# Two-block transformer forward pass with delta-rule, windowed and memory attention

A Trainium2 kernel in Tile, and a series of changes to it. Each change is traced through the code, then its result is given.

The kernel runs a first block and then a second block over 512 tokens of width 1024, with features or tokens on the 128 partitions. Weights stream through `chunk`, which splits them into a high and a low part, so that `gemm_f` and `gemm_t` build each product from three matmuls per k tile in PSUM. In the first block, the q, k and v projections feed a chunked delta rule: `keys`, `values`, `key_grams` and `query_grams` prepare operands, a blockwise inverse builds `Us`, and `scan` carries the state. Generators in `g.bg` advance by `g.tick`, and `g.later` defers a call by a number of ticks, so the Python order of those calls fixes which write precedes which read. Tile pools give out the slots, and Tile adds the semaphores that keep each dependency in that order.

## The inputs

The reference program's inputs, by name, type and shape:

~~~text
x: float32 [1, 512, 1024]
norm_w: float32 [1, 1024]
w_in: float32 [1, 1024, 9224]
conv_w: float32 [1, 4, 1, 1536]
dn_a_log: float32 [1, 4]
dn_dt_bias: float32 [1, 4]
dn_norm_w: float32 [1, 128]
q_norm_w: float32 [1, 3, 128]
k_norm_w: float32 [1, 3, 128]
w_branch_dn: float32 [1, 512, 1024]
w_branch_swa: float32 [1, 512, 1024]
w_out: float32 [1, 1024, 1024]
mem_2: float32 [1, 256, 1024]
ffn1_norm_2: float32 [2, 1024]
ffn1_w_in_2: float32 [2, 1024, 5632]
ffn1_w_out_2: float32 [2, 2816, 1024]
mix_norm_2: float32 [2, 1024]
w_mix_in_2: float32 [2, 1024, 1696]
mla_q_norm_2: float32 [2, 256]
mla_w_uq_2: float32 [2, 256, 768]
mla_kv_norm_2: float32 [2, 128]
mla_w_ukv_2: float32 [2, 128, 1024]
mla_q_gain_2: float32 [2, 96]
mla_k_gain_2: float32 [2, 96]
swa_q_gain_2: float32 [2, 64]
swa_k_gain_2: float32 [2, 64]
swa_sink_2: float32 [2, 4]
na_q_gain_2: float32 [2, 64]
na_k_gain_2: float32 [2, 64]
na_rel_bias_2: float32 [2, 4, 15, 31]
grp_out_gain_2: float32 [2, 1024]
w_mix_out_2: float32 [2, 1024, 1024]
mem_norm_x_2: float32 [2, 1024]
mem_norm_m_2: float32 [2, 1024]
mem_w_q_2: float32 [2, 1024, 256]
mem_w_kv_2: float32 [2, 1024, 512]
mem_q_gain_2: float32 [2, 64]
mem_k_gain_2: float32 [2, 64]
mem_w_o_2: float32 [2, 256, 1024]
ffn2_norm_2: float32 [2, 1024]
ffn2_w_in_2: float32 [2, 1024, 5632]
ffn2_w_out_2: float32 [2, 2816, 1024]
block_norm_2: float32 [2, 1024]
~~~

## The kernel

This version passes the check below. Parts that the changes do not touch are left out, as marked.

~~~python
from contextlib import ExitStack
import numpy as np
import concourse.bass as bass
import concourse.tile as tile
from concourse import mybir
F32 = mybir.dt.float32
F32R = mybir.dt.float32r
BF16 = mybir.dt.bfloat16
AF = mybir.ActivationFunctionType
OP = mybir.AluOpType
AX = mybir.AxisListType
T = 512
D = 1024
KD = D // 128
L2 = 2
FF = 2816
NFF = FF // 128
HFF = NFF // 2
EPS = 1e-6
NEG = -1e30
CH = 2176
def _cols(v, n):
    return np.ascontiguousarray(v.reshape(n, 128).T)
def _ktile(w):
    k, c = w.shape
    return np.ascontiguousarray(w.reshape(k // 128, 128, c).transpose(1, 0, 2)).reshape(128, -1)
def _chunks(w, width):
    return np.stack([_ktile(w[:, i:i + width]) for i in range(0, w.shape[1], width)])
class Packer:
    def __init__(self):
        self.parts, self.at, self.n = [], {}, 0
    def add(self, name, a):
        a = np.asarray(a, np.float32).reshape(128, -1)
        self.at[name] = (self.n, a.shape[1])
        self.parts.append(a)
        self.n += a.shape[1]
    def array(self):
        return np.ascontiguousarray(np.concatenate(self.parts, axis=1))
def _rows(v):
    v = np.asarray(v, np.float32).reshape(1, -1)
    return np.broadcast_to(v, (128, v.shape[1]))
def _rope_tables(theta):
    inv = np.float32(1) / (np.float32(theta) ** (np.arange(0, 32, 2, dtype=np.float32) / np.float32(32)))
    if theta == 500000.0:
        inv = np.float32(theta) ** (-np.arange(0, 32, 2, dtype=np.float32) / np.float32(32))
    ang = np.arange(T, dtype=np.float32)[:, None] * inv[None, :]
    return np.cos(ang).astype(np.float32), np.sin(ang).astype(np.float32)
# ... lines 48 to 73 left out
MASKS = {"maskT": 0, "M1": 1, "M1T": 2, "M2": 3, "M4": 4, "M8": 5, "M16": 6, "M32": 7}
# ... lines 75 to 95 left out
def prep(I):
    I = {k: np.asarray(v) for k, v in I.items()}
    A = {}
# ... lines 99 to 125 left out
    p.add("alog", _rows(np.tile(I["dn_a_log"][0], 4)))
    p.add("dt", _rows(np.tile(I["dn_dt_bias"][0], 4)))
# ... lines 128 to 189 left out
    A = {k: np.ascontiguousarray(v, np.float32) for k, v in A.items()}
    return A, (P0.at, P1.at, P2.at)
class Prog:
    def __init__(self, ctx, tc, A, at, O):
        self.tc, self.nc, self.A, self.at, self.O = tc, tc.nc, A, at, O
        P = lambda n, b, **k: ctx.enter_context(tc.tile_pool(name=n, bufs=b, **k))
# ... lines 196 to 205 left out
        PS = bass.MemoryType.PSUM
# ... lines 207 to 210 left out
    def start(self):
        self.cst = self.const("cst", self.at[0])
        self.ident = self.c("ident")
        self.ones = self.c("ones")
        self.half = self.p_c.tile([128, 1], F32, name="half")
        self.nc.vector.memset(self.half, -0.5)
    def later(self, n, fn, *a):
        self.due.append((self.clock + n, len(self.due), fn, a))
    def tick(self, steps=1):
        self.clock += 1
        while True:
            run = [d for d in self.due if d[0] <= self.clock]
            if not run:
                break
            d = min(run, key=lambda d: d[0])
            self.due.remove(d)
            d[2](*d[3])
        for _ in range(steps):
            self.step()
    def step(self):
        while self.bg:
            try:
                next(self.bg[0])
                return True
            except StopIteration:
                self.bg.pop(0)
        return False
    def flush(self):
        while self.due:
            self.tick(0)
        while self.step():
            pass
    def const(self, name, at, tag=None):
        n = self.A[name].shape[1]
        t = self.p_c.tile([128, n], F32, name=name, tag=tag or name)
        self.nc.sync.dma_start(t, self.A[name])
        return t, at
    def c(self, name, src=None):
        t, at = src or self.cst
        o, n = at[name]
        return t[:, o:o + n]
    def b(self, dt=F32):
        return self.p_b.tile([128, 512], dt, name="b", tag="b")
    def p(self):
        return self.p_p.tile([128, 768], F32, name="p", tag="p")
    def pt(self):
        return self.p_pt.tile([128, 768], F32, name="pt", tag="pt")
    def x4(self, dt=F32R):
        return self.p_x.tile([128, 4, 512], dt, name="x", tag="x")
    def h(self, dt=F32):
        return self.p_h.tile([128, 4, 512], dt, name="h", tag="h")
    def acc(self):
        return self.q_acc.tile([128, 512], F32, name="acc", tag="acc")
    def ss(self):
        return self.q_s.tile([128, 512], F32, name="ss", tag="ss")
    def st(self):
        return self.q_t.tile([128, 512], F32, name="st", tag="st")
    def small(self, n=32):
        assert n <= 32
        return self.p_s.tile([128, 32], F32, name="s", tag="s", bufs=20)[:, :n]
    def chunk(self, ap, parts=1, low=None):
# ... lines 272 to 274 left out
        h = self.p_w.tile([128, CH], F32R, name="wh", tag="wh")
        l = self.p_w.tile([128, CH], F32R, name="wl", tag="wl")
        for o in range(0, n, CH // 2):
            m = min(CH // 2, n - o)
            r = self.p_raw.tile([128, CH // 2], F32, name="raw", tag="raw")
# ... lines 280 to 285 left out
        return h[:, :n], l[:, :n]
    def chunk3(self, ap, k, parts=1, low=None):
        h, l = self.chunk(ap, parts, low)
        return h.rearrange("p (k c) -> p k c", k=k), l.rearrange("p (k c) -> p k c", k=k)
    def split(self, src, hi, lo, scale=None):
# ... lines 291 to 294 left out
        else:
            nc.scalar.activation(hi, src, AF.Copy, scale=scale)
            nc.vector.scalar_tensor_tensor(lo, src, scale, hi.bitcast(F32), op0=OP.mult, op1=OP.subtract)
    def gemm_f(self, ps, wh, wl, c0, c1, x, first=True, last=True):
        mm = self.nc.tensor.matmul
        n = len(x)
        for k, (xh, xl) in enumerate(x):
            a, b = wh[:, k, c0:c1], wl[:, k, c0:c1]
            mm(ps, a, xh, start=first and k == 0, stop=False)
            mm(ps, a, xl, start=False, stop=False)
            mm(ps, b, xh, start=False, stop=last and k == n - 1)
    def gemm_f2(self, pa, pb, wh, wl, c0, x, late=1):
        mm = self.nc.tensor.matmul
        n = len(x)
        for ks in (range(n - late), range(n - late, n)):
            for ps, c in ((pa, c0), (pb, c0 + 128)):
                for k in ks:
# ... lines 312 to 314 left out
                    mm(ps, b, x[k][0], start=False, stop=k == n - 1, skip_group_check=True)
    def gemm_t(self, ps, x, sel, wh, wl, c0, c1, ks=None):
        mm = self.nc.tensor.matmul
        n = len(x)
        part = dict(skip_group_check=True) if ks else {}
        for k in ks or range(n):
            a, b = sel(x[k][0]), sel(x[k][1])
            mm(ps, a, wh[:, k, c0:c1], start=k == 0, stop=False, **part)
            mm(ps, a, wl[:, k, c0:c1], start=False, stop=False, **part)
            mm(ps, b, wh[:, k, c0:c1], start=False, stop=k == n - 1, **part)
    def turn(self, ps, src, n=4):
        for i in range(n):
            self.nc.tensor.transpose(ps[:, i * 128:(i + 1) * 128], src(i), self.ident)
    def rsqrt(self, out, ms, scale, eps=EPS):
        n = ms.shape[1]
        self.nc.vector.tensor_scalar(out, ms, scale, eps, op0=OP.mult, op1=OP.add)
        self.nc.gpsimd.tensor_tensor(out, out, self.half.to_broadcast([128, n]), op=OP.pow)
    def norm_split(self, xt, gain, out=None, n=T, parts_first=False):
        return Norm(self, xt, gain, out, n, parts_first)
    def col_sums(self, acc, sels):
        ps = self.st()
        for i, s in enumerate(sels):
            self.nc.tensor.matmul(ps[:, i:i + 1], s(acc), self.ones[:, 0:1], start=True, stop=True)
        return ps[:, :len(sels)]
    def row_ps(self, cols):
        ps = self.ss()
        for i in range(4):
            self.nc.tensor.matmul(ps[:, i * 128:(i + 1) * 128], cols[:, i:i + 1].to_broadcast([128, 128]),
                                  self.ident, start=True, stop=True)
        return ps
    def row(self, cols, R=None):
        ps = self.row_ps(cols)
        if R is None:
            R = self.p_r.tile([128, 512], F32, name="R", tag="R")
        self.nc.scalar.activation(R, ps, AF.Copy)
        return R
    def piped(self, items, lag=2):
        n = len(items)
        for i in range(n + lag + 1):
            for stage, j in ((1, i - lag), (0, i), (2, i - lag - 1)):
                if 0 <= j < n:
                    items[j][stage]()
            yield
    def pipe(self, items, lag=2, steps=1):
        for _ in self.piped(items, lag):
            self.tick(steps)
class Norm:
    def __init__(self, g, xt, gain, out=None, n=T, parts_first=False):
        self.g, self.acc, self.parts, self.n = g, None, [], n
        for k in range(KD):
            if out is None and k % 4 == 0:
                hi, lo = g.x4(), g.x4()
            xh, xl = out[k] if out else (hi[:, k % 4], lo[:, k % 4])
            g.split(xt(k), xh, xl, gain[:, k:k + 1])
            self.parts.append((xh, xl))
            if not parts_first:
                self.acc = self.add(self.acc, xt(k), None)
# ... lines 372 to 375 left out
    def add(self, acc, x, scale, engine=None):
# ... lines 377 to 382 left out
        if acc is None:
            return sq
        (engine or nc.gpsimd).tensor_tensor(acc, acc, sq, op=OP.add)
        return acc
    def cols(self, extra=()):
        if self._rc is None:
            g = self.g
            sels = [nat(i) for i in range(self.n // 128)] + list(extra)
            self._rc = g.p_s.tile([128, 8], F32, name="rc", tag="rc", bufs=3)[:, :len(sels)]
            g.rsqrt(self._rc, g.col_sums(self.acc, sels), 1.0 / D)
        return self._rc
    def row(self):
        if self._R is None:
            self._R = self.g.row(self.cols())
        return self._R
def nat(i):
    return lambda t: t[:, i * 128:(i + 1) * 128]
def mod4(r):
    return lambda t: t[:, r:T:4]
def by_col(t):
    return t.rearrange("p (r c) -> p c r", r=8)
def bc(col, n):
    return col[:, :, None].to_broadcast([128, col.shape[1], n])
def tview(xt):
    return lambda k: xt[k // 4][:, k % 4]
def hs(h):
    return slice(h * 128, (h + 1) * 128)
def v3(t):
    return t.rearrange("p (h i) -> p h i", h=4)
def first_block(g):
    nc, A = g.nc, g.A
    xt = [g.h(), g.h()]
    X = tview(xt)
    g.start()
    nc.sync.dma_start(X(0), A["x"][0])
    wba = g.chunk3(A["w_ba"], 8)
    for k in range(1, KD):
        nc.sync.dma_start(X(k), A["x"][k])
    norm = g.norm_split(X, g.c("norm_w"), parts_first=True)
    nw = g.chunk3(A["w_qkv"][2], 8, 1, nc.gpsimd)
    x = norm.parts
    c1 = g.const("c1", g.at[1], tag="c12")
    C = lambda n: g.c(n, c1)
    cb = g.p_c.tile([128, 8, 128], BF16, name="cb", tag="cbt")
    for i in range(2):
        t = g.p()[:, :512]
        nc.sync.dma_start(t, A["cb"][:, i * 512:(i + 1) * 512])
        nc.vector.tensor_copy(cb[:, i * 4:i * 4 + 4], v3(t))
    CB = lambda n: cb[:, MASKS[n]][:, None].to_broadcast([128, 4, 128])
    identb = g.p_c.tile([128, 128], BF16, name="identb")
    nc.vector.tensor_copy(identb, g.ident)
    psba = g.acc()
    g.gemm_f(psba, *wba, 0, 128, x)
    col = g.p_s.tile([128, 12, 16], F32, name="col", bufs=1)
    cv = lambda i: col[:, i]
    c4 = lambda i: col[:, i].rearrange("p (t h) -> p t h", t=4)
    BETA, SP, T1, T2, EA, GG, EGC, EGS, RK, RQ, RKB, FK = range(12)
    cp = lambda i, p: col[:, i, p * 4:p * 4 + 4]
    def rates():
        rc = norm.cols([mod4(i) for i in range(4)])
        R = norm.row()
        ba = g.b()
        nc.vector.tensor_tensor(ba[:8], psba[:8], R[:8], op=OP.mult)
        g.later(1, rates2, ba)
# ... lines 447 to 468 left out
    conv = C("conv").rearrange("p (m j) -> p m j", m=12)
    qkv, sums = {}, {}
    def conv_tile(ps, which, h):
        m = which * 4 + h
        xp = g.p()
        nc.gpsimd.memset(xp[:, 0:3], 0.0)
        nc.vector.tensor_tensor(xp[:, 3:515], ps, norm.row(), op=OP.mult)
        y = g.b()
        nc.scalar.activation(y, xp[:, 0:512], AF.Copy, scale=conv[:, m, 0:1])
        for i in range(1, 4):
            nc.vector.scalar_tensor_tensor(y, xp[:, i:i + 512], conv[:, m, i:i + 1], y, op0=OP.mult, op1=OP.add)
        o = qkv[which][:, h]
        nc.scalar.activation(o, y, AF.Silu)
        if which < 2:
            sq = g.b()
            nc.scalar.activation(sq, o, AF.Square)
            g.later(2, sum_tile, which, h, sq)
    def sum_tile(which, h, sq):
        if h == 0:
            sums[which] = g.st()
        for p in range(4):
            nc.tensor.matmul(sums[which][:, p * 4 + h:p * 4 + h + 1], sq[:, hs(p)], g.ones[:, 0:1], start=True, stop=True)
        if h == 3:
            s = sums.pop(which)
            if which == 1:
                g.rsqrt(cv(RK), s[:, :16], 1.0)
                nc.vector.tensor_tensor(cv(RKB), cv(RK), cv(BETA), op=OP.mult)
                g.bg.append(keys())
            else:
                g.rsqrt(cv(RQ), s[:, :16], 128.0, EPS * 128.0)
    S = {}
    egl = g.p_s.tile([128, 4, 2, 4], F32, name="egl", bufs=1)
    dts = {}
    def keys():
        k4 = qkv[1]
        decays()
        S["kb"] = kb4 = g.h()
        for h in range(4):
            psb, psk = g.ss(), g.ss()
            for dst, src in ((psb, RKB), (psk, RK)):
                for p in range(4):
                    nc.tensor.matmul(dst[:, hs(p)], col[:, src, p * 4 + h:p * 4 + h + 1].to_broadcast([128, 128]), g.ident, start=True, stop=True)
            nc.vector.tensor_tensor(kb4[:, h], k4[:, h], psb, op=OP.mult)
            nc.vector.tensor_tensor(k4[:, h], k4[:, h], psk, op=OP.mult)
            yield
        S["kbg"], S["kdec"] = g.h(), g.h()
        for p in range(4):
            ps = g.st()
            g.turn(ps, lambda h: k4[:, h, hs(p)])
            nc.vector.tensor_tensor(v3(S["kbg"][:, p]), v3(ps), bc(cp(FK, p), 128), op=OP.mult)
            nc.vector.tensor_tensor(v3(S["kdec"][:, p]), v3(ps), bc(cp(EGS, p), 128), op=OP.mult)
            yield
    def values():
        S["vb"] = g.h()
        for p in range(4):
            ps = g.st()
            g.turn(ps, lambda h: qkv[2][:, h, hs(p)])
            nc.vector.tensor_tensor(v3(S["vb"][:, p]), v3(ps), bc(cp(BETA, p), 128), op=OP.mult)
            yield
    def decay(p):
        G = g.b()
        nc.gpsimd.tensor_tensor(v3(G), C("tri")[:, None].to_broadcast([128, 4, 128]), bc(cp(GG, p), 128), op=OP.mult)
        return G
    def between(p):
        G = decay(p)
        yield
        ps = g.ss()
        nc.tensor.matmul(ps, C("suf"), G, start=True, stop=False)
        nc.tensor.matmul(v3(ps), identb, CB("maskT"), start=False, stop=True)
        dts[p] = g.b()
        nc.scalar.activation(dts[p], ps, AF.Exp)
    def gram(name, p, rhs):
        if name not in S:
            S[name] = g.h()
        ps = g.ss()
        for h in range(4):
            nc.tensor.matmul(ps[:, hs(h)], qkv[1][:, h, hs(p)], rhs[:, h, hs(p)], start=True, stop=True)
        nc.vector.tensor_tensor(S[name][:, p], ps, dts[p], op=OP.mult)
    def key_grams():
        for p in range(4):
            yield from between(p)
            yield
            gram("N", p, S["kb"])
        S.pop("kb")
    def query_grams():
        S["qe"] = g.h()
        G = decay(0)
        for p in range(4):
            yield
            ps, eg = g.ss(), g.b()
            nc.tensor.matmul(ps, g.ones, G, start=True, stop=True)
            nc.scalar.activation(eg, ps, AF.Exp)
            nc.gpsimd.tensor_copy(egl[:, p], v3(eg)[:, :, 63:128:64].rearrange("p h c -> p c h"))
            nc.vector.tensor_tensor(S["qe"][:, :, hs(p)], qkv[0][:, :, hs(p)], v3(eg), op=OP.mult)
            if p < 3:
                G = decay(p + 1)
            yield
            gram("at", p, qkv[0])
            dts.pop(p)
        qkv.clear()
    for n, which in enumerate((1, 2, 0)):
        qkv[which] = g.h()
        for half in range(2):
            wh, wl = nw if n == 0 and half == 0 else g.chunk3(A["w_qkv"][which * 2 + half], 8, 1, nc.gpsimd)
            for j in range(2):
                ps = g.acc()
                g.gemm_f(ps, wh, wl, j * 128, j * 128 + 128, x)
                if n == 0 and half == 0 and j == 0:
                    rates()
                conv_tile(ps, which, half * 2 + j)
                g.tick(2 if n < 2 else 5)
        if which == 2:
            g.bg += [values(), key_grams()]
    while g.step():
        pass
    rc, R = norm.cols(), norm.row()
    g.bg.append(query_grams())
    idb = g.ident[:, None].to_broadcast([128, 4, 128])
    Ts, Us = {}, {}
    N4 = S.pop("N")
    T4 = g.h()
    for p in range(4):
        N = N4[:, p]
        Ts[p], Us[p] = T4[:, p], g.b()
        ps = g.st()
        g.turn(ps, lambda h: N[:, hs(h)])
        nc.vector.tensor_tensor(v3(Ts[p]), v3(ps), CB("M1"), op=OP.mult)
        nc.vector.tensor_tensor(v3(Ts[p]), v3(Ts[p]), idb, op=OP.add)
        nc.gpsimd.tensor_tensor(v3(Us[p]), v3(N), CB("M1T"), op=OP.mult)
        nc.gpsimd.tensor_tensor(v3(Us[p]), v3(Us[p]), idb, op=OP.add)
    Xs = {}
    def part(t, b, i):
        return t.rearrange("p (h n two b) -> p h n two b", h=4, two=2, b=b)[:, :, :, i]
    def packed(ps, b):
        return ps[:, :256].rearrange("p (h n b) -> p h n b", h=4, b=b)
    def inv_mm(ps, lhsT, rhs):
        for h in range(4):
            nc.tensor.matmul(ps[:, h], lhsT[:, hs(h)], rhs[:, h], start=True, stop=True)
    def inv_x(p, b):
        ps = packed(g.ss(), b)
        inv_mm(ps, N4[:, p], part(Ts[p], b, 0))
        Xs[p] = g.p()[:, :512]
        nc.gpsimd.memset(Xs[p], 0.0)
        m = cb[:, MASKS[f"M{b}"]].rearrange("p (n two b) -> p n two b", two=2, b=b)[:, :, 0]
        nc.vector.tensor_tensor(part(Xs[p], b, 0), ps, m[:, None].to_broadcast([128, 4, 64 // b, b]), op=OP.mult)
    def inv_tu(p, b):
        X = Xs.pop(p)
        if b < 32:
            pst = packed(g.acc(), b)
            inv_mm(pst, Us[p], part(X, b, 0))
            t = part(Ts[p], b, 0)
            nc.vector.tensor_tensor(t, t, pst, op=OP.add)
        psu = packed(g.st(), b)
        u = part(Us[p], b, 1)
        inv_mm(psu, X, u)
        nc.vector.tensor_tensor(u, u, psu, op=OP.add)
    seq = [(b, p) for b in (2, 4, 8, 16, 32) for p in range(4)]
    for i in range(len(seq) + 2):
        if i < len(seq):
            inv_x(seq[i][1], seq[i][0])
        if i >= 2:
            inv_tu(seq[i - 2][1], seq[i - 2][0])
        g.tick()
    g.flush()
    nw4 = g.h()
    for p in range(4):
        ps = g.ss()
        for h in range(4):
            nc.tensor.matmul(ps[:, hs(h)], S["kbg"][:, p, hs(h)], Us[p][:, hs(h)], start=True, stop=True)
        nc.scalar.activation(nw4[:, p], ps, AF.Copy, scale=-1.0)
    S.pop("kbg")
    z4, dnT = g.h(), g.h()
    dng = C("dng")
    def scan():
        St = None
        for p in range(4):
            U = Us.pop(p)
            psv = g.ss()
            for h in range(4):
                nc.tensor.matmul(psv[:, hs(h)], U[:, hs(h)], S["vb"][:, p, hs(h)], start=h == 0, stop=False, skip_group_check=True)
            pso = g.st()
            vn = g.pt()[:, :512]
            for c in range(2):
                r = slice(c * 64, c * 64 + 64)
                tk = slice(p * 128 + c * 64, p * 128 + c * 64 + 64)
                hc = lambda h: slice(h * 128 + c * 64, h * 128 + c * 64 + 64)
                first, last = p == 0 and c == 0, p == 3 and c == 1
                if not first:
                    for h in range(4):
                        nc.tensor.matmul(psv[r, hs(h)], nw4[:, p, hc(h)], St[:, hs(h)], start=False, stop=True, skip_group_check=True)
                nc.scalar.activation(vn[r], psv[r], AF.Copy)
                if not last:
                    Sn = g.p()[:, :512]
                    if not first:
                        nc.gpsimd.tensor_tensor(v3(Sn), v3(St), bc(egl[:, p, c], 128), op=OP.mult)
                if not first:
                    for h in range(4):
                        nc.tensor.matmul(pso[r, hs(h)], S["qe"][:, h, tk], St[:, hs(h)], start=h == 0, stop=False, skip_group_check=True)
                yield
                if not last:
                    pss = g.ss()
                    for h in range(4):
                        nc.tensor.matmul(pss[:, hs(h)], S["kdec"][r, p, hs(h)], vn[r, hs(h)], start=True, stop=True)
                    if first:
                        nc.vector.tensor_copy(Sn, pss)
                    else:
                        nc.vector.tensor_tensor(Sn, Sn, pss, op=OP.add)
                    St = Sn
                for h in range(4):
                    nc.tensor.matmul(pso[r, hs(h)], S["at"][r, p, hc(h)], vn[r, hs(h)], start=first and h == 0, stop=True, skip_group_check=True)
                yield
            sq = g.b()
            nc.scalar.activation(sq, pso, AF.Square)
            ms, f = g.small(8), g.small(4)
            rq = cp(RQ, p)
            nc.vector.reduce_sum(ms[:, 0:4], v3(sq), axis=AX.X)
            nc.vector.tensor_tensor(ms[:, 4:8], rq, rq, op=OP.mult)
            nc.vector.tensor_tensor(ms[:, 0:4], ms[:, 0:4], ms[:, 4:8], op=OP.mult)
            g.rsqrt(f, ms[:, 0:4], 1.0 / 128)
            nc.vector.tensor_tensor(f, f, rq, op=OP.mult)
            o = g.b()
            nc.vector.tensor_tensor(v3(o), v3(pso), bc(f, 128), op=OP.mult)
            nc.gpsimd.tensor_tensor(o, o, z4[:, p], op=OP.mult)
            g.later(4, finish, p, o)
    def finish(p, o):
        ps = g.st()
        g.turn(ps, lambda h: o[:, hs(h)])
        nc.scalar.activation(dnT[:, :, hs(p)], v3(ps), AF.Copy)
    for half in range(2):
        wh, wl = g.chunk3(A["w_dnz"][half], 8)
        for p in range(4):
            ps = g.acc()
            g.gemm_t(ps[:, :256], x, nat(p), wh, wl, 0, 256)
            z = z4[:, p, half * 256:half * 256 + 256]
            nc.scalar.activation(z, ps[:, :256], AF.Silu, scale=rc[:, p:p + 1])
            zv = z.rearrange("p (h d) -> p h d", h=2)
            nc.gpsimd.tensor_tensor(zv, zv, dng[:, None].to_broadcast([128, 2, 128]), op=OP.mult)
            if half == 0 and p == 0:
                g.bg.append(scan())
            g.tick()
    zs4 = g.h()
    for half in range(2):
        wh, wl = g.chunk3(A["w_swz"][half], 8)
        for j in range(2):
            ps = g.acc()
            g.gemm_f(ps, wh, wl, hs(j).start, hs(j).stop, x)
            z = zs4[:, half * 2 + j]
            nc.vector.tensor_tensor(z, ps, R, op=OP.mult)
            nc.scalar.activation(z, z, AF.Silu)
            g.tick(2)
    swT = g.h()
    def attn_first(hd, q4, k4, v4):
        sc = 128 ** -0.5
        mask = C("mask")
        pso = g.ss()
        for r in range(4):
            s0, s1 = g.ss(), g.ss()
            nc.tensor.matmul(s0, q4[:, 0, hs(r)], k4[:, 0], start=True, stop=True)
            for i in (1, 2):
                nc.tensor.matmul(s1[:, hs(i - 1)], q4[:, i, hs(r)], k4[:, i, hs(r)], start=True, stop=True)
            P = g.p()
            m = g.small(6)
            nc.vector.tensor_tensor_reduce(P[:, :512], s0, mask[:, (3 - r) * 128:(7 - r) * 128], -sc, 3e38, OP.add, OP.min, m[:, 0:1])
            nc.vector.tensor_tensor_reduce(P[:, 512:], s1[:, :256], mask[:, 896:1152], -sc, m[:, 0:1], OP.add, OP.min, m[:, 1:2])
            nc.scalar.activation(P, P, AF.Exp, scale=-1.0, bias=m[:, 1:2], accum_out=m[:, 2:3])
            nc.vector.reciprocal(m[:, 3:4], m[:, 2:3])
            nc.vector.tensor_scalar(P, P, m[:, 3:4], None, op0=OP.mult)
            yield
            t0, t1 = g.st(), g.st()
            PT = g.pt()
            g.turn(t0, lambda i: P[:, hs(i)])
            g.turn(t1, lambda i: P[:, hs(4 + i)], 2)
            nc.scalar.activation(PT[:, :512], t0, AF.Copy)
            nc.vector.tensor_copy(PT[:, 512:], t1[:, :256])
            yield
            for i in range(6):
                v = v4[:, i, 0:128] if i < 4 else v4[:, r, hs(i - 3)]
                nc.tensor.matmul(pso[:, hs(r)], v, PT[:, hs(i)], start=i == 0, stop=i == 5)
        nat_r = lambda t: t.rearrange("p (l r) -> p r l", r=4)
        nc.vector.tensor_tensor(nat_r(swT[:, hd]), pso.rearrange("p (r l) -> p r l", r=4), nat_r(zs4[:, hd]), op=OP.mult)
        yield
    gain = {0: C("qg").rearrange("p (g d) -> p g d", g=3), 1: C("kg").rearrange("p (g d) -> p g d", g=3)}
    cos, sin = C("cos").rearrange("p (r d) -> p r d", r=4), C("sin").rearrange("p (r d) -> p r d", r=4)
    heads = {}
    def prepare(ys, blocks, qk):
        n = len(qk)
        ms, f = g.small(4 * n), g.small(4 * n)
        y4 = lambda t: t.rearrange("p (r b d) -> p r b d", r=2, b=2)
# ... lines 757 to 762 left out
        for r in range(4):
            for jj, j in enumerate(qk):
                i = blocks[j][1]
                y = y4(ys[r // 2])[:, r % 2, j]
                nc.vector.scalar_tensor_tensor(y, y, f[:, r * n + jj:r * n + jj + 1], gain[i // 3][:, i % 3], op0=OP.mult, op1=OP.mult)
        for i in range(2):
            y = y4(ys[i])[:, :, qk[0]:qk[-1] + 1]
            co = cos[:, 2 * i:2 * i + 2, None].to_broadcast([128, 2, n, 32])
            si = sin[:, 2 * i:2 * i + 2, None].to_broadcast([128, 2, n, 32])
            tv = g.b()[:, :64 * n].rearrange("p (r b d) -> p r b d", r=2, b=n)
            nc.gpsimd.tensor_tensor(tv[..., 0:16], y[..., 16:32], si[..., 0:16], op=OP.mult)
            nc.gpsimd.tensor_tensor(tv[..., 16:32], y[..., 0:16], si[..., 16:32], op=OP.mult)
            nc.gpsimd.tensor_tensor(y[..., 0:32], y[..., 0:32], co, op=OP.mult)
            nc.gpsimd.tensor_tensor(y[..., 0:32], y[..., 0:32], tv, op=OP.add)
    def place(ys, blocks, qk):
        for j in qk:
            hd, i = blocks[j]
            ps = g.st()
            g.turn(ps, lambda r: ys[r // 2].rearrange("p (r b d) -> p r b d", r=2, b=2)[:, r % 2, j])
            nc.scalar.activation(heads[hd][i // 3][:, i % 3], ps, AF.Copy)
    for ci in range(18):
        wh, wl = g.chunk3(A["w_swa"][ci], 8)
        blocks = [divmod(2 * ci + j, 9) for j in range(2)]
        for hd, i in blocks:
# ... lines 787 to 790 left out
        for r in range(4):
            ps = g.acc()
            g.gemm_t(ps[:, :256], x, mod4(r), wh, wl, 0, 256)
            if qk:
                c = slice(qk[0] * 128, qk[-1] * 128 + 128)
                y = ys[r // 2].rearrange("p (r n) -> p r n", r=2)[:, r % 2]
                nc.scalar.activation(y[:, c], ps[:, c], AF.Copy, scale=rc[:, 4 + r:5 + r])
            for j, (hd, i) in enumerate(blocks):
                if i >= 6:
                    nc.scalar.activation(heads[hd][2][:, r, hs(i - 6)], ps[:, hs(j)], AF.Copy, scale=rc[:, 4 + r:5 + r])
            g.tick()
        if qk:
            prepare(ys, blocks, qk)
            g.later(4, place, ys, blocks, qk)
        for hd, i in blocks:
            if i == 8:
                g.bg.append(attn_first(hd, *heads[hd]))
    parts = {}
    def branch(i, src):
        hi, lo = g.h(F32R), g.h(F32R)
        for k in range(4):
            g.split(src[:, k], hi[:, k], lo[:, k])
        parts[i] = [(hi[:, k], lo[:, k]) for k in range(4)]
    sig = []
    for m in range(8):
        wh, wl = g.chunk3(A["w_gate"][m], 8)
        for j in range(2):
            ps = g.acc()
            g.gemm_f(ps, wh, wl, j * 128, j * 128 + 128, x)
            k = 2 * m + j
            if k % 4 == 0:
                sig.append(g.h())
            s = sig[k // 4][:, k % 4]
            nc.vector.tensor_tensor(s, ps, R, op=OP.mult)
# ... lines 825 to 827 left out
            if k == 13:
                branch(1, swT)
            g.tick(2)
    g.flush()
    merged = []
    for half in range(2):
        wd = g.chunk3(A["w_bdn"][half], 4)
        ws = g.chunk3(A["w_bsw"][half], 4)
        for j in range(4):
            m = half * 4 + j
            pd, pw = g.acc(), g.ss()
            g.gemm_f(pd, *wd, j * 128, j * 128 + 128, parts[0])
            g.gemm_f(pw, *ws, j * 128, j * 128 + 128, parts[1])
            a, b = g.b(), g.b()
            nc.vector.tensor_tensor(a, pd, sig[m // 4][:, m % 4], op=OP.mult)
            nc.vector.tensor_tensor(b, pw, sig[2 + m // 4][:, m % 4], op=OP.mult)
            nc.gpsimd.tensor_tensor(a, a, b, op=OP.add)
            if j == 0:
                hi, lo = g.x4(), g.x4()
            mh, ml = hi[:, j], lo[:, j]
            g.split(a, mh, ml)
            merged.append((mh, ml))
    xt = [g.h(), g.h()]
    X = tview(xt)
    for k in range(KD):
        nc.sync.dma_start(X(k), A["x"][k])
    for m in range(4):
        wh, wl = g.chunk3(A["w_out"][m], 8)
        pa, pb = g.acc(), g.acc()
        g.gemm_f2(pa, pb, wh, wl, 0, merged, 2 if m == 0 else 1)
        for j, ps in enumerate((pa, pb)):
            k = 2 * m + j
            nc.vector.tensor_tensor(X(k), X(k), ps, op=OP.add)
    return xt
def ffn(g, name, l, xt, x, row):
    nc, A = g.nc, g.A
    X = tview(xt)
    wa, wb = A[f"{name}_a{l}"], A[f"{name}_b{l}"]
    for half in range(2):
        hh, hl = [g.h(F32R) for _ in range(3)], [g.h(F32R) for _ in range(3)]
        hv = [(hh[f // 4][:, f % 4], hl[f // 4][:, f % 4]) for f in range(HFF)]
        for f in range(HFF):
            wh, wl = g.chunk3(wa[half * HFF + f], 8)
            pg, pu = g.acc(), g.acc()
            g.gemm_f2(pg, pu, wh, wl, 0, x) if half == 0 and f == 0 else (
                g.gemm_f(pg, wh, wl, 0, 128, x), g.gemm_f(pu, wh, wl, 128, 256, x))
            R = row()
            s, t = g.b(), g.b()
            nc.vector.tensor_tensor(s, pg, R, op=OP.mult)
            nc.scalar.activation(s, s, AF.Silu)
            nc.vector.tensor_tensor(t, pu, R, op=OP.mult)
            nc.vector.tensor_tensor(t, t, s, op=OP.mult)
            g.split(t, *hv[f])
            g.tick()
        for d in range(KD):
            wh, wl = g.chunk3(wb[half * KD + d], HFF)
            ps = g.ss()
            g.gemm_f(ps, wh, wl, 0, 128, hv)
            nc.vector.scalar_tensor_tensor(X(d), ps, 0.5, X(d), op0=OP.mult, op1=OP.add)
            g.tick()
class Attn:
    def __init__(self, g, nh, d, qT, kT, v, o, window=None, bias=None, sink=None, done=None, by_head=False, per=1):
        self.g, self.nh, self.d, self.qT, self.kT, self.v, self.o = g, nh, d, qT, kT, v, o
        self.window, self.bias, self.sink, self.done, self.by_head = window, bias, sink, done, by_head
        self.st, self.per, self.step = {}, per, nh // per
    def items(self):
        order = [(h, i) for h in range(self.nh) for i in range(4)] if self.by_head else [(i, h) for i in range(4) for h in range(self.nh // self.per)]
        return [tuple((lambda f, a=a, b=b: (lambda: f(a, b)))(f) for f in (self.scores, self.turn, self.values)) for a, b in order]
    def tile_head(self, a, b):
        return (b, a) if self.by_head else (a, b)
    def scores(self, a, b):
# ... lines 899 to 918 left out
        P = g.p()
# ... lines 920 to 930 left out
    def turn(self, a, b):
        g, nc = self.g, self.g.nc
        i, h = self.tile_head(a, b)
        lo, hi = self.window(i)
        n = (hi - lo) * self.per
        P = self.st.pop((a, b))
        t = g.st()
        g.turn(t, lambda k: P[:, hs(k)], n)
        PT = g.pt()
        if self.per > 1:
            nc.vector.tensor_copy(PT[:, :n * 128], t[:, :n * 128])
        else:
            nc.scalar.activation(PT[:, :n * 128], t[:, :n * 128], AF.Copy)
        self.st[a, b] = PT
    def values(self, a, b):
        g, nc = self.g, self.g.nc
        i, h = self.tile_head(a, b)
        n_in, d = 4 if self.by_head else self.nh, self.d
        lo, hi = self.window(i)
        PT = self.st.pop((a, b))
        if b == 0:
            self.pso = g.acc()
        n = hi - lo
        for j in range(self.per):
            c, hj = (b + j * self.step) * d, h + j * self.step
            for k in range(n):
                nc.tensor.matmul(self.pso[:, c:c + d], PT[:, hs(j * n + k)], self.v(lo + k, hj), start=k == 0, stop=k == n - 1)
        if b < n_in // self.per - 1:
            return
        m = self.st.pop(a)
        l = m[:, n_in:2 * n_in]
        r = m[:, 2 * n_in:3 * n_in]
        if self.sink is not None:
            nc.vector.tensor_tensor(r, m[:, :n_in], self.sink, op=OP.subtract)
            nc.scalar.activation(r, r, AF.Exp)
            nc.vector.tensor_tensor(l, l, r, op=OP.add)
        nc.vector.reciprocal(r, l)
        hv = lambda t: t.rearrange("p (h d) -> p h d", h=n_in)
        o = self.o(a)
        nc.vector.tensor_tensor(o if self.by_head else hv(o), hv(self.pso[:, :n_in * d]), bc(r, d), op=OP.mult)
        if self.done:
            self.done(a)
def near(i):
    return max(i - 1, 0), min(i + 2, 4)
# ... lines 975 to 983 left out
def gain_col(g, name, l, scale):
    t = g.small(1)
    g.nc.vector.scalar_tensor_tensor(t, g.c(f"{name}qg{l}"), scale, g.c(f"{name}kg{l}"), op0=OP.mult, op1=OP.mult)
    return t
# ... lines 988 to 1010 left out
        def X(k):
            if k % 2 == 0:
                self.raw = g.b()
                nc.sync.dma_start(self.raw, A["mem"][:, k * 256:(k + 2) * 256])
            return self.raw[:, (k % 2) * 256:(k % 2) * 256 + 256]
# ... lines 1016 to 1030 left out
    def turn(self):
        g = self.g
        ps = g.st()
        g.turn(ps, lambda n: self.k[:, (n % 2) * 256 + (n // 2) * 128:(n % 2) * 256 + (n // 2) * 128 + 128])
        self.kT = g.b(F32R), g.b(F32R)
        g.split(ps, *self.kT)
def mixer(g, l, xt, c2):
    nc, A = g.nc, g.A
    X = tview(xt)
# ... lines 1040 to 1045 left out
    def latent(k, ps, gain):
        sq = g.b()
        nc.scalar.activation(sq, ps, AF.Square)
        g.split(ps, chi[:, k], clo[:, k], gain)
        sqs.append(sq)
# ... lines 1051 to 1061 left out
    rc = g.p_s.tile([128, 8], F32, name="rc", tag="rc", bufs=3)
# ... lines 1063 to 1066 left out
    fc = g.p_s.tile([128, 8], F32, name="fc", tag="fc", bufs=1)
# ... lines 1068 to 1081 left out
    kr = g.p_s.tile([128, 4, 32], F32, name="kr", tag="kr", bufs=1)
# ... lines 1083 to 1100 left out
    def turned(z, c, hi, lo, gain=None):
        ps = g.st()
        g.turn(ps, lambda i: z[:, i, hs(c)])
        g.split(ps, hi, lo, gain)
# ... lines 1105 to 1112 left out
    def turns_now():
        nonlocal turns
        for n, t in enumerate(turns):
            g.later(1 + n, group_turn, *t)
        turns = None
# ... lines 1118 to 1147 left out
    def swa_bias(j):
        return lambda h, lo, hi: swab[:, h, (lo - j + 1) * 128:(hi - j + 1) * 128]
# ... lines 1150 to 1153 left out
    tabs = g.p_c.tile([128, 2, 2, 4, 32], F32, name="tabs", tag="cbt")
# ... lines 1155 to 1183 left out
    def vpart(i, hh):
        return zs[:, i, 256:] if hh else znv[:, i, 256:]
# ... lines 1186 to 1194 left out
    kk = g.p_s.tile([128, 4, 32], F32, name="kk", tag="kk", bufs=1)
    ks = g.small(4)
    uw = {}
    def queries(hh, i):
# ... lines 1199 to 1210 left out
        g.later(3, heads_out, y, q, i, True)
    def keys(hh, i):
        if i == 0:
            mkk[hh] = g.x4(F32)
        wkv, k = uw["kv"], mkk[hh]
        if hh == 0:
            k2 = g.small(32)
            nc.scalar.activation(k2, kr[:, i], AF.Square, accum_out=ks[:, i:i + 1])
            nc.gpsimd.tensor_copy(kk[:, i], kr[:, i])
            rope(g, kk[:, i:i + 1], tk, i, 1)
        ps = g.acc()
        g.gemm_t(ps[:, :256], ckv, nat(i), *wkv, 512 + hh * 256, 768 + hh * 256)
        nc.scalar.activation(vpart(i, hh), ps[:, :256], AF.Copy, scale=fc[:, 4 + i:5 + i])
        y = g.b()[:, :384]
        kv = h4(y)
        ps = g.acc()
        g.gemm_t(ps[:, :256], ckv, nat(i), *wkv, hh * 256, hh * 256 + 256)
        nc.scalar.activation(kv[:, :, :64], h4(ps[:, :256]), AF.Copy, scale=fc[:, 4 + i:5 + i])
        sq, m = g.b()[:, :256], g.small(8)
        nc.scalar.activation(h4(sq), kv[:, :, :64], AF.Square)
        nc.vector.reduce_sum(m[:, :4], h4(sq), axis=AX.X)
        nc.vector.tensor_scalar(m[:, :4], m[:, :4], ks[:, i:i + 1], None, op0=OP.add)
        g.rsqrt(m[:, 4:8], m[:, :4], 1.0 / 96)
        nc.vector.tensor_tensor(kv[:, :, :64], kv[:, :, :64], bc(m[:, 4:8], 64), op=OP.mult)
        nc.vector.tensor_tensor(kv[:, :, 64:], kk[:, i:i + 1].to_broadcast([128, 4, 32]), bc(m[:, 4:8], 32), op=OP.mult)
        g.later(3, heads_out, y, k, i, False)
    def mla_prep(items):
        for f, hh, i in items:
            f(hh, i)
            yield
# ... lines 1241 to 1261 left out
    def rest():
        yield from mla_prep([(keys, 1, i) for i in range(4)])
        turns_now()
# ... lines 1265 to 1287 left out
def memory(g, l, xt, mem):
    nc, A = g.nc, g.A
    X = tview(xt)
# ... lines 1291 to 1294 left out
    def place(i, z):
        ps = g.st()
        g.turn(ps, lambda hp: z[:, hs(hp)], 2)
        g.split(ps[:, :256].rearrange("p (k t) -> p k t", k=2), qT[:, :2, hs(i)], qT[:, 2:, hs(i)], gq)
    def query(i, ps):
        z = g.b()[:, :256]
        nc.scalar.activation(z, ps[:, :256], AF.Copy, scale=norm.cols()[:, i:i + 1])
        head_norm(g, z, 4, 64)
        g.later(2, place, i, z)
# ... lines 1304 to 1343 left out
def second_block(g, xt):
    nc = g.nc
    X = tview(xt)
# ... lines 1347 to 1349 left out
    for l in range(L2):
# ... lines 1351 to 1356 left out
        if l + 1 < L2:
            gg = g.p_s.tile([128, 8], F32, name="gg", tag="gg", bufs=1)
# ... lines 1359 to 1364 left out
            def row(norm=norm, acc2=acc2, gb=gb, state=state):
                if not state:
                    rc = norm.cols()
                    t = g.small(8)
                    nc.vector.tensor_tensor(t[:, :4], rc, rc, op=OP.mult)
                    nc.vector.tensor_tensor(t[:, :4], t[:, :4], g.col_sums(acc2, [nat(i) for i in range(4)]), op=OP.mult)
                    g.rsqrt(t[:, 4:8], t[:, :4], 1.0 / D)
                    nc.vector.tensor_tensor(t[:, 4:8], t[:, 4:8], rc, op=OP.mult)
                    state["R"] = g.row(t[:, 4:8])
                    ps = g.row_ps(rc)
                    for k in range(KD):
                        nc.vector.scalar_tensor_tensor(X(k), X(k), gb[:, k:k + 1], ps, op0=OP.mult, op1=OP.mult)
                return state["R"]
# ... lines 1378 to 1392 left out
def body(tc, A, at, O):
    with ExitStack() as ctx:
        g = Prog(ctx, tc, A, at, O)
        second_block(g, first_block(g))
def kernel(**inputs):
# ... lines 1398 to 1402 left out
    A = {k[3:]: nc.dram_tensor(k, v.shape, mybir.dt.from_np(v.dtype), kind="ExternalInput").ap() for k, v in arrays.items()}
    O = {"out": nc.dram_tensor("out_0", (KD, 128, T), F32, kind="ExternalOutput").ap()}
# ... lines 1405 to 1410 left out
~~~

## The check

Each version is built for the chip and then run in the instruction-level simulator with its race detector on. The run must end, and the outputs must be finite and agree with the reference within bounds. A version can fail by a data race (a PSUM bank conflict among them), a semaphore race, a deadlock, NaN or inf, wrong values, a read of memory that it has not written, or a refusal by the build. The simulator fills memory that was never written with NaN and refuses most reads of bytes that still belong to an earlier tile. Tile gives a tile its slot at its first write; tiles of one tag take their slots in the order in which the code first writes them, while other ready work may be reordered; a deadlock over slots is found when the kernel is built.

## Change 1, to the kernel above

~~~diff
--- before.py
+++ after.py
@@ -419,7 +419,7 @@
     for k in range(1, KD):
         nc.sync.dma_start(X(k), A["x"][k])
     norm = g.norm_split(X, g.c("norm_w"), parts_first=True)
-    nw = g.chunk3(A["w_qkv"][2], 8, 1, nc.gpsimd)
+    nw = g.chunk3(A["w_qkv"][0], 8, 1, nc.gpsimd)
     x = norm.parts
     c1 = g.const("c1", g.at[1], tag="c12")
     C = lambda n: g.c(n, c1)
@@ -493,7 +493,7 @@
             if which == 1:
                 g.rsqrt(cv(RK), s[:, :16], 1.0)
                 nc.vector.tensor_tensor(cv(RKB), cv(RK), cv(BETA), op=OP.mult)
-                g.bg.append(keys())
+                g.bg += [keys(), key_grams()]
             else:
                 g.rsqrt(cv(RQ), s[:, :16], 128.0, EPS * 128.0)
     S = {}
@@ -565,8 +565,8 @@
             yield
             gram("at", p, qkv[0])
             dts.pop(p)
-        qkv.clear()
-    for n, which in enumerate((1, 2, 0)):
+        qkv.pop(0), qkv.pop(1)
+    for n, which in enumerate((0, 1, 2)):
         qkv[which] = g.h()
         for half in range(2):
             wh, wl = nw if n == 0 and half == 0 else g.chunk3(A["w_qkv"][which * 2 + half], 8, 1, nc.gpsimd)
@@ -576,13 +576,11 @@
                 if n == 0 and half == 0 and j == 0:
                     rates()
                 conv_tile(ps, which, half * 2 + j)
-                g.tick(2 if n < 2 else 5)
-        if which == 2:
-            g.bg += [values(), key_grams()]
+                g.tick(4)
     while g.step():
         pass
     rc, R = norm.cols(), norm.row()
-    g.bg.append(query_grams())
+    g.bg += [query_grams(), values()]
     idb = g.ident[:, None].to_broadcast([128, 4, 128])
     Ts, Us = {}, {}
     N4 = S.pop("N")
@@ -607,8 +605,6 @@
     def inv_x(p, b):
         ps = packed(g.ss(), b)
         inv_mm(ps, N4[:, p], part(Ts[p], b, 0))
-        Xs[p] = g.p()[:, :512]
-        nc.gpsimd.memset(Xs[p], 0.0)
         m = cb[:, MASKS[f"M{b}"]].rearrange("p (n two b) -> p n two b", two=2, b=b)[:, :, 0]
         nc.vector.tensor_tensor(part(Xs[p], b, 0), ps, m[:, None].to_broadcast([128, 4, 64 // b, b]), op=OP.mult)
     def inv_tu(p, b):
@@ -622,14 +618,24 @@
         u = part(Us[p], b, 1)
         inv_mm(psu, X, u)
         nc.vector.tensor_tensor(u, u, psu, op=OP.add)
-    seq = [(b, p) for b in (2, 4, 8, 16, 32) for p in range(4)]
-    for i in range(len(seq) + 2):
-        if i < len(seq):
-            inv_x(seq[i][1], seq[i][0])
-        if i >= 2:
-            inv_tu(seq[i - 2][1], seq[i - 2][0])
+    def inverse():
+        seq = [(b, p) for b in (2, 4, 8, 16, 32) for p in range(4)]
+        ahead = []
+        for i in range(-2, len(seq) + 2):
+            if i + 2 < len(seq):
+                ahead.append((g.p if (i + 2) % 5 < 3 else g.pt)()[:, :512])
+                nc.gpsimd.memset(ahead[-1], 0.0)
+            if 0 <= i < len(seq):
+                Xs[seq[i][1]] = ahead.pop(0)
+                inv_x(seq[i][1], seq[i][0])
+            if i >= 2:
+                inv_tu(seq[i - 2][1], seq[i - 2][0])
+            if i >= 0:
+                yield
+    for _ in inverse():
         g.tick()
     g.flush()
+    qkv.clear()
     nw4 = g.h()
     for p in range(4):
         ps = g.ss()
~~~

This change reorders the projections to q, k, v, queues key_grams behind keys and values behind query_grams, and clears the inverse's X tiles two steps early, alternating between p and pt. Two things are to be checked: whether each tile in ahead gets a slot whose last inv_tu read comes earlier, and whether the h pool holds qkv[2] until values alongside T4, S["qe"] and S["at"].

Trip i appends and clears tile i+2, pops tile i for `inv_x`, and runs `inv_tu` on tile i-2, the last reader of that tile. Five tiles, i-2 to i+2, are live. `(i + 2) % 5 < 3` puts three of any five neighbours in `p`, as many as the old lag of two kept there, and two in `pt`. `query_grams` and `values` take neither tag. Among these tiles, a reused slot's earlier owner has a lower index, and its `inv_tu` reads nothing of the newer tile, so the memset follows those reads.

As the inverse starts, `qkv[0]`, `qkv[1]`, `qkv[2]`, `S["kbg"]`, `S["kdec"]`, `N4` and `T4` hold seven h slots. `S["qe"]` and `S["at"]` make nine. The kernel above holds nine there too, with `S["vb"]` in place of `qkv[2]`.

`values` stands behind `query_grams`, so `S["vb"]` is first written after the last reads of `qkv[0]` and `qkv[1]`, whose two slots come free. `query_grams` pops only keys 0 and 1, and `values` is drained before `qkv.clear()`.

Verdict: it passes the check.

Result: the version passed the check.

## Change 2, to the kernel above

~~~diff
--- before.py
+++ after.py
@@ -588,6 +588,7 @@
     N4 = S.pop("N")
     T4 = g.h()
     for p in range(4):
+        g.step()
         N = N4[:, p]
         Ts[p], Us[p] = T4[:, p], g.b()
         ps = g.st()
@@ -596,6 +597,7 @@
         nc.vector.tensor_tensor(v3(Ts[p]), v3(Ts[p]), idb, op=OP.add)
         nc.gpsimd.tensor_tensor(v3(Us[p]), v3(N), CB("M1T"), op=OP.mult)
         nc.gpsimd.tensor_tensor(v3(Us[p]), v3(Us[p]), idb, op=OP.add)
+        g.step()
     Xs = {}
     def part(t, b, i):
         return t.rearrange("p (h n two b) -> p h n two b", h=4, two=2, b=b)[:, :, :, i]
@@ -622,13 +624,27 @@
         u = part(Us[p], b, 1)
         inv_mm(psu, X, u)
         nc.vector.tensor_tensor(u, u, psu, op=OP.add)
-    seq = [(b, p) for b in (2, 4, 8, 16, 32) for p in range(4)]
-    for i in range(len(seq) + 2):
-        if i < len(seq):
-            inv_x(seq[i][1], seq[i][0])
-        if i >= 2:
-            inv_tu(seq[i - 2][1], seq[i - 2][0])
-        g.tick()
+    def inverse():
+        seq = [(b, p) for b in (2, 4, 8, 16, 32) for p in range(4)]
+        for i in range(len(seq) + 2):
+            if i < len(seq):
+                inv_x(seq[i][1], seq[i][0])
+            if i >= 2:
+                inv_tu(seq[i - 2][1], seq[i - 2][0])
+            yield
+    while g.step():
+        pass
+    g.bg.append(inverse())
+    zs4 = g.h()
+    for half in range(2):
+        wh, wl = g.chunk3(A["w_swz"][half], 8)
+        for j in range(2):
+            ps = g.acc()
+            g.gemm_f(ps, wh, wl, hs(j).start, hs(j).stop, x)
+            z = zs4[:, half * 2 + j]
+            nc.vector.tensor_tensor(z, ps, R, op=OP.mult)
+            nc.scalar.activation(z, z, AF.Silu)
+            g.tick(5)
     g.flush()
     nw4 = g.h()
     for p in range(4):
@@ -694,28 +710,18 @@
         ps = g.st()
         g.turn(ps, lambda h: o[:, hs(h)])
         nc.scalar.activation(dnT[:, :, hs(p)], v3(ps), AF.Copy)
-    for half in range(2):
-        wh, wl = g.chunk3(A["w_dnz"][half], 8)
-        for p in range(4):
+    wz = [g.chunk3(A["w_dnz"][half], 8) for half in range(2)]
+    g.bg.append(scan())
+    for p in range(4):
+        for half in range(2):
             ps = g.acc()
-            g.gemm_t(ps[:, :256], x, nat(p), wh, wl, 0, 256)
+            g.gemm_t(ps[:, :256], x, nat(p), *wz[half], 0, 256)
             z = z4[:, p, half * 256:half * 256 + 256]
             nc.scalar.activation(z, ps[:, :256], AF.Silu, scale=rc[:, p:p + 1])
             zv = z.rearrange("p (h d) -> p h d", h=2)
             nc.gpsimd.tensor_tensor(zv, zv, dng[:, None].to_broadcast([128, 2, 128]), op=OP.mult)
-            if half == 0 and p == 0:
-                g.bg.append(scan())
-            g.tick()
-    zs4 = g.h()
-    for half in range(2):
-        wh, wl = g.chunk3(A["w_swz"][half], 8)
-        for j in range(2):
-            ps = g.acc()
-            g.gemm_f(ps, wh, wl, hs(j).start, hs(j).stop, x)
-            z = zs4[:, half * 2 + j]
-            nc.vector.tensor_tensor(z, ps, R, op=OP.mult)
-            nc.scalar.activation(z, z, AF.Silu)
             g.tick(2)
+    g.flush()
     swT = g.h()
     def attn_first(hd, q4, k4, v4):
         sc = 128 ** -0.5
~~~

This change runs the inverse as a background generator under the w_swz projection, adds steps while Ts and Us are built, and loops w_dnz by p with both weight halves loaded. Two things are to be checked: whether the wh and wl slots hold both pairs in wz through the loop, and whether both halves of z4[:, p] are written before scan reads them.

`wz` takes two `wh` and two `wl` tiles, and every read of them after `chunk` is `g.gemm_t(ps[:, :256], x, nat(p), *wz[half], 0, 256)`. `scan` and `finish` load no chunk; the next `chunk3` is that of `w_swa`, after `g.flush()`. Two live pairs are also what the merge loop asks for, where `wd` is read until j = 3 and `ws` from j = 0.

`scan` yields four times per p, so the tail that multiplies `o` by `z4[:, p]` runs in step 4p+5. `g.bg` is empty before the append and each tick gives two steps, which puts that tail in tick 2p+3. Both halves of `z4[:, p]` are written before tick 2p+2; for p = 3 the tail falls in the flush.

The earlier `zs4` fits as well. `while g.step()` has drained `query_grams`, so `N4`, `T4`, `kbg`, `kdec`, `vb`, `qe`, `at` and `zs4` make eight h tiles, against nine in the kernel above. `inverse` has 22 trips: 20 in the ticks, two in the flush, all before the matmuls for `nw4` read `Us`.

Verdict: it passes the check.

Result: the version passed the check.

## Change 3, on top of change 2

~~~diff
--- before.py
+++ after.py
@@ -710,16 +710,17 @@
         ps = g.st()
         g.turn(ps, lambda h: o[:, hs(h)])
         nc.scalar.activation(dnT[:, :, hs(p)], v3(ps), AF.Copy)
-    wz = [g.chunk3(A["w_dnz"][half], 8) for half in range(2)]
-    g.bg.append(scan())
-    for p in range(4):
-        for half in range(2):
+    for half in range(2):
+        wh, wl = g.chunk3(A["w_dnz"][half], 8)
+        for p in range(4):
             ps = g.acc()
-            g.gemm_t(ps[:, :256], x, nat(p), *wz[half], 0, 256)
+            g.gemm_t(ps[:, :256], x, nat(p), wh, wl, 0, 256)
             z = z4[:, p, half * 256:half * 256 + 256]
             nc.scalar.activation(z, ps[:, :256], AF.Silu, scale=rc[:, p:p + 1])
             zv = z.rearrange("p (h d) -> p h d", h=2)
             nc.gpsimd.tensor_tensor(zv, zv, dng[:, None].to_broadcast([128, 2, 128]), op=OP.mult)
+            if half == 0 and p == 0:
+                g.bg.append(scan())
             g.tick(2)
     g.flush()
     swT = g.h()
~~~

This change returns the w_dnz loop to half outside and p inside, loading one weight half at a time and appending scan after the first block, while keeping g.tick(2). Two things are to be checked: whether finish has written every part of dnT before branch reads it, and whether both halves of z4[:, p] are written before scan multiplies o by them.

`finish` writes `dnT[:, :, hs(p)]` and is queued by `g.later(4, finish, p, o)`. Eight ticks of two steps make 16 scan steps, so the tail of p = 3 runs in the step loop of `g.flush()`, after its due loop. That last `finish` waits for the fourth tick of the `w_swa` loop. `branch` is defined only after that loop, so `dnT` is complete when it is read.

`scan` yields four times per p, so the tail with `nc.gpsimd.tensor_tensor(o, o, z4[:, p], op=OP.mult)` for p = 0 runs in step 5. `scan` is appended before the first tick, so step 5 lies in tick 3, which follows the block half = 0, p = 2. The block half = 1, p = 0, which writes `z4[:, 0, 256:512]`, comes only before tick 5.

The multiply therefore reads columns 256 to 511 of `z4[:, 0]` before any line has written them. Tile keeps each dependency in program order, so it holds the later activation behind this read. The bytes are what the slot held before `z4`, and heads 2 and 3 would be wrong on a chip too.

Verdict: it reads memory that it has not written, or goes out of bounds.

Result: the version read memory that it had not written, or went out of bounds.

~~~text
RuntimeError: Attempt to read data for sbuf tensor h_1549 (id: 152) accessed memory that's potentially conflicting with
  - h_914 (line 261, 
~~~
